# A change to a kernel

A Trainium2 kernel in Tile for eight cores. Each change is traced through the code before it is run; then its result is given, and at the end why.

## The inputs

From the reference program:

~~~python
D_MODEL = 1024
BATCH = 1
SEQ = 1024
DEPTH = 1
D_MIX = D_MODEL
M_HEADS = 4
M_DH = 96
M_W = M_HEADS * M_DH
M_CHUNK = 64
M_CONV = 4
A_HEADS = 6
A_KV = 2
A_DH = 64
A_W = A_HEADS * A_DH
A_KVW = A_KV * A_DH
WINDOW = 128
S_HEADS = 4
S_DH = 64
S_W = S_HEADS * S_DH
S_BLOCK = 128
EPS = 1e-6
SPLITS = (M_W, M_W, M_HEADS, M_HEADS, M_W,
          A_W, A_KVW, A_KVW, A_W,
          S_W, S_W, S_W, S_W)
N_IN = int(sum(SPLITS))
OFFSETS = tuple(int(o) for o in np.cumsum(SPLITS)[:-1])
kernel_name = "hymba_style_mlstm_swa_stickbreak"
_drawn_inputs = setup_float32
def setup_float32(seed: int = 0) -> dict:
    key = jax.random.key(0)
    ks = jax.random.split(key, 20)
    nrm = jax.random.normal
    f32 = jnp.float32
    d = D_MODEL
    return {
        "x": nrm(ks[0], (BATCH, SEQ, d), f32),
        "c": nrm(ks[1], (BATCH, d), f32),
        "w_mod": nrm(ks[2], (DEPTH, d, 3 * d), f32) * (0.5 * d ** -0.5),
        "b_mod": nrm(ks[3], (DEPTH, 3 * d), f32) * 0.02,
        "g_pre": 1.0 + 0.05 * nrm(ks[4], (DEPTH, d), f32),
        "g_post": 1.0 + 0.05 * nrm(ks[5], (DEPTH, d), f32),
        "w_in": nrm(ks[6], (DEPTH, d, N_IN), f32) * d ** -0.5,
        "m_conv_w": nrm(ks[7], (DEPTH, M_CONV, M_W), f32) * M_CONV ** -0.5,
        "m_conv_b": nrm(ks[8], (DEPTH, M_W), f32) * 0.02,
        "m_wq": nrm(ks[9], (DEPTH, M_HEADS, M_DH, M_DH), f32) * M_DH ** -0.5,
        "m_wk": nrm(ks[10], (DEPTH, M_HEADS, M_DH, M_DH), f32) * M_DH ** -0.5,
        "m_b_i": nrm(ks[11], (DEPTH, M_HEADS), f32) * 0.1,
        "m_b_f": 3.0 + 0.5 * nrm(ks[12], (DEPTH, M_HEADS), f32),
        "m_norm_g": 1.0 + 0.05 * nrm(ks[13], (DEPTH, M_W), f32),
        "m_skip": 1.0 + 0.05 * nrm(ks[14], (DEPTH, M_W), f32),
        "a_sinks": nrm(ks[15], (DEPTH, A_HEADS), f32) * 0.5,
        "w_out": nrm(ks[16], (DEPTH, D_MIX, d), f32) * D_MIX ** -0.5,
    }
def setup_float32(seed=0):
    import zlib
    import numpy as np
    out = dict(_drawn_inputs(seed))
    spreads = {}
    factors = {'g_post': 3.543,
     'm_conv_b': 7.75,
     'm_b_i': 200.0,
     'm_norm_g': 5.603,
     'm_skip': 8.0,
     'a_sinks': 140.601}
    for name, (base, spread) in spreads.items():
        noise = np.random.default_rng([zlib.crc32(name.encode()), seed]).standard_normal(out[name].shape)
        drawn = base * np.exp(spread * noise) if base else spread * noise
        out[name] = __import__('jax').numpy.asarray(drawn.astype(out[name].dtype))
    for name, factor in factors.items():
        out[name] = (out[name] * factor).astype(out[name].dtype)
    return out
def setup_inputs():
    return {k: jnp.asarray(v).astype(jnp.bfloat16) for k, v in setup_float32(0).items()}
~~~

## The kernel

This version passes the check below. Parts that the changes do not touch are left out, as marked.

~~~python
import numpy as np
import ml_dtypes
import concourse.bass as bass
from concourse import masks
from concourse import mybir
from concourse.libnrt import PhysicalAddress, logical_to_physical_core_id
from concourse.kernels.custom_comms.operand import get_peer_info
BF = mybir.dt.bfloat16
F32 = mybir.dt.float32
ALU = mybir.AluOpType
ACTF = mybir.ActivationFunctionType
AX = mybir.AxisListType
CORES = ("core_a", "core_b", "hbm")
GROUPS = [list(range(8))]
EPS = 1e-6
SLOPES = [2.0 ** (-8.0 * (n + 1) / 6.0) for n in range(6)]
O_MU, O_MV, O_MI, O_MZ = 0, 384, 768, 776
O_AQ, O_AK, O_AV, O_AZ = 1160, 1544, 1672, 1800
O_SQ, O_SK, O_SV, O_SZ = 2184, 2440, 2696, 2952
def input_shard_spec():
    return {
        "w_mod": (None, CORES, None),
        "c": (None, CORES),
    }
def _peer(arm, r):
    logical = arm.logical - arm.logical % 8 + r
    d = PhysicalAddress.from_phys(logical_to_physical_core_id(logical, arm.node_id_4), node_id=arm.node_id_4)
    mask = get_peer_info(arm.pa, d).peer_dma_mask
    return d, mask, bin(mask).count("1")
# ... lines 30 to 61 left out
def kernel(tc, ins, outs):
    nc = tc.nc
    V, A, P, T, SP = nc.vector, nc.scalar, nc.gpsimd, nc.tensor, nc.sync
# ... lines 65 to 70 left out
    with tc.sbuf_pool(name="sb", bufs=1) as sb, tc.psum_pool(name="ps", bufs=1) as pp:
        def tile(shape, dt, name, bufs=1, tag=None):
            return sb.tile(shape, dt, name=name, tag=tag or name, bufs=bufs)
        cnt = [0]
        def pst(shape, dt=F32, tag="mm", bufs=None):
            cnt[0] += 1
            return pp.tile(shape, dt, name=f"{tag}{cnt[0]}", tag=tag, bufs=bufs or {"mm": 2, "x": 5, "acc": 1}[tag])
        def after(b, a):
            b, a = getattr(b, "ins", b), getattr(a, "ins", a)
            tc.add_manual_dep(b, a.name, mybir.DependencyInfo(mybir.DependencyClass.NoSync, mybir.DependencyReason.DATA), reason="order")
            return b
        ms = tc.manual_schedule()
        ms.__enter__()
        zer = tile([128, 128], BF, "zer")
        zer5 = tile([128, 512], BF, "zer5")
        V.memset(zer5[:], 0.0)
        V.memset(zer[:], 0.0)
        xb2 = tile([128, 2, 1024], BF, "xb2")
        rowsA = tile([32, 128], BF, "rowsA")
        ident_ = tile([128, 128], BF, "ident_")
        ident = ident_[:]
        negones_ = tile([128, 128], BF, "negones_")
        negones = negones_[:]
        V.memset(negones, -1.0)
        rowsG = tile([8, 128], BF, "rowsG")
        r8 = lambda ap: ap.rearrange("o (j p) -> (o j) p", p=128)
        ccol = tile([128, 1], BF, "ccol")
        wm = tile([128, 3072], BF, "wm")
        wmv = ins["w_mod"][0]
        trin_ = tile([128, 128], BF, "trin_")
        trin = trin_[:]
        A.dma_start(out=ccol[:], in_=ins["c"].rearrange("o p -> p o"))
        A.dma_start(out=wm[:, 0:1024], in_=wmv[:, 0:1024])
        A.dma_start(out=wm[:, 1024:2048], in_=wmv[:, 1024:2048])
        A.preload_act_table_set("silu_and_others")
        P.dma_start(out=rowsA[8:32], in_=r8(ins["b_mod"]))
        P.dma_start(out=rowsA[0:8], in_=r8(ins["g_pre"]))
        masks.make_identity(nc, ident)
        rowsB = tile([28, 96], BF, "rowsB")
        P.dma_start(out=rowsB[0:16], in_=ins["m_conv_w"][0].rearrange("k (g c) -> (k g) c", c=96))
        P.dma_start(out=rowsB[16:20], in_=ins["m_conv_b"].rearrange("o (g c) -> (o g) c", c=96))
        P.dma_start(out=rowsB[20:24], in_=ins["m_norm_g"].rearrange("o (g c) -> (o g) c", c=96))
        P.dma_start(out=rowsB[24:28], in_=ins["m_skip"].rearrange("o (g c) -> (o g) c", c=96))
        P.dma_start(out=rowsG[:], in_=r8(ins["g_post"]))
        wi = ins["w_in"][0].rearrange("(k p) c -> p k c", p=128)
        bulk = []
        late = []
        def loads2():
            held = late[1:]
            late.clear()
            for args in held:
                bulk_dma(*args)
        def bulk_dma(o, i, depth=680000):
            if late:
                late.append((o, i, depth))
                return
            size = 2 if o.dtype == BF else 4
            for n_ in o.shape:
                size *= n_
            d = SP.dma_start(out=o, in_=i)
            ahead = 0
            for d0, s0 in reversed(bulk):
                if ahead >= depth:
                    tc.add_manual_dep(d.ins, d0.ins.name, mybir.DependencyInfo(mybir.DependencyClass.Sync, mybir.DependencyReason.DATA), reason="bulk depth")
                    break
                ahead += s0
            bulk.append((d, size))
        def xload(b, who):
            xv = ins["x"][0, bass.ds(who * 128, 128)].rearrange("(t h) d -> h t d", h=2)
            for hh in range(2):
                bulk_dma(xb2[64 * hh:64 * hh + 64, b], xv[hh])
        xload(1, pid)
        xload(0, prv)
        def wload(name, c0, n, parts=2):
            w = tile([128, 8, n], BF, name)
            st = 8 // parts
            for a in range(parts):
                bulk_dma(w[:, st * a:st * a + st], wi[:, st * a:st * a + st, c0:c0 + n])
            return w
        bif = tile([128, 2, 4], BF, "bif")
        wG = wload("wG", O_MI, 8, 1)
        wS = wload("wS", O_SQ, 512, 8)
        flg = tile([128, 1], F32, "flg")
        bulk_dma(flg[:], tabs["flg"][bass.ds(nz, 1)].rearrange("o p c -> (o p) c"))
        f8 = tile([8, 144], F32, "f8")
        bulk_dma(f8[:], tabs["f8"][:, :])
        ident8, stril8, ones8 = f8[:, 0:8], f8[:, 8:16], f8[:, 16:144]
        erow = f8[:, 16:144]
        perm = tile([128, 128], F32, "perm")
        bulk_dma(perm[:], tabs["perm"][:, :])
        wMu = wload("wMu", O_MU, 384, 4)
        wqk = tile([96, 2, 4, 96], BF, "wqk")
        bulk_dma(wqk[:, 0], ins["m_wq"][0].rearrange("g d e -> d g e"))
        bulk_dma(wqk[:, 1], ins["m_wk"][0].rearrange("g d e -> d g e"))
        wMv = wload("wMn", O_MV, 384, 4)
        relt = tile([128, 256], BF, "relt")
        bulk_dma(relt[:], tabs["relt"][bass.ds(nz, 1)].rearrange("o p c -> (o p) c"))
        snk = tile([128, 6], BF, "snk")
        bulk_dma(snk[:], ins["a_sinks"][0:1, :].partition_broadcast(128).rearrange("p o f -> p (o f)"))
        mmask = tile([128, 2, 128], BF, "mmask")
        bulk_dma(mmask[:], tabs["mmask"][bass.ds(h, 1)].rearrange("o p (b t) -> (o p) b t", b=2))
        wA = wload("wA", O_AQ, 640, 4)
        wSv = wload("wSv", O_SV, 256, 2)
        bulk_dma(wm[:, 2048:3072], wmv[:, 2048:3072])
        wZm = wload("wZm", O_MZ, 384, 4)
        wZs = wload("wZs", O_SZ, 256, 2)
        wZa = wload("wZa", O_AZ, 384, 4)
        smask = tile([128, 4, 128], BF, "smask")
        bulk_dma(smask[:], tabs["smask"][bass.ds(h, 1)].rearrange("o p (b t) -> (o p) b t", b=4))
        bulk_dma(trin, tabs["trin"][:, :])
        wo = ins["w_out"][0]
        wo_as = tile([128, 5, 1024], BF, "wo_as")
        wo_m = tile([96, 4, 1024], BF, "wo_m")
        wov = wo[384:1024].rearrange("(b p) d -> p b d", p=128)
        wov2 = wo[0:384].rearrange("(g p) d -> p g d", p=96)
        for b in range(5):
            bulk_dma(wo_as[:, b:b + 1], wov[:, b:b + 1], 200000)
        late.append(None)
        for gg in range(4):
            bulk_dma(wo_m[:, gg:gg + 1], wov2[:, gg:gg + 1], 200000)
        mhalf = tile([128, 4], F32, "mhalf")
        V.memset(mhalf[:], -0.5)
        gmod = tile([128, 8], F32, "gmod")
        epsc = tile([128, 1], F32, "epsc")
        V.memset(epsc[:], EPS)
        onesr = tile([128, 128], F32, "onesr")
        V.memset(onesr[:], 1.0)
        onesb = tile([128, 128], BF, "onesb")
        V.memset(onesb[:], 1.0)
        vMs = tile([128, 8, 97], BF, "vMs")
        V.memset(vMs[:, :, 96:97], 1.0)
        moda = tile([128, 8, 16], F32, "moda")
        gMs, gMr = [tile([128, 8, 2], F32, n) for n in ("gMs", "gMr")]
        qkMs, qkMr = [tile([96, 8, 192], BF, n) for n in ("qkMs", "qkMr")]
        vMr = tile([128, 8, 97], BF, "vMr")
        qkSs, qkSr = [tile([64, 8, 192], BF, n) for n in ("qkSs", "qkSr")]
        vSs, vSr = [tile([128, 8, 40], F32, n) for n in ("vSs", "vSr")]
        ymS, ymr = [tile([96, 8, 64], BF, n) for n in ("ymS", "ymr")]
        ysS, ysr = [tile([128, 8, 64], BF, n) for n in ("ysS", "ysr")]
        shared = [moda, gMr, qkMr, vMr, qkSr, vSr, ymr, ysr]
        cc_ctx = tc.collective(replica_groups=GROUPS, shared_outs=[s_[:] for s_ in shared], sems=8)
        cc = cc_ctx.__enter__()
        def coll(k, out_ap, in_ap, **pat):
            inc = cc.remote_dma_broadcast_einops(out_ap, in_ap, remote_sem=cc.sems[k], **pat)
            trig = cc.last_trigger
            cc.wait_inc(cc.sems[k], inc, acquire=[out_ap])
            return trig
        A2A = dict(rearrange="R p S f -> S p R f")
        S = {}
        def keep_warm(n, tag="acc"):
            if S.get("live") is not None:
                live = S["live"]
                for _ in range(n):
                    T.matmul(live, zer[:], zer5[:, 0:live.shape[1]], start=False, stop=False, skip_group_check=True)
                return
            warm = pst([128, 512], tag=tag)
            for _ in range(n):
                T.matmul(warm[:], zer[:], zer5[:], start=True, stop=True, skip_group_check=True)
        keep_warm(6)
        A.activation(ccol[:], ccol[:], ACTF.Silu)
        A.preload_act_table_set("natural_log_exp_and_others")
        tps = pst([128, 32], BF)
        T.transpose(tps[:], rowsA[:], ident[0:32, 0:32])
        colA = tile([128, 32], F32, "colA")
        V.tensor_copy(colA[:], tps[:])
        V.tensor_scalar(colA[:, 8:32], colA[:, 8:32], 0.125, None, ALU.mult)
        V.tensor_scalar(colA[:, 16:24], colA[:, 16:24], 0.125, None, ALU.add)
        mps = pst([128, 16])
        for j in range(16):
            T.matmul(mps[:, j:j + 1], wm[:, 128 * j:128 * (j + 1)], ccol[:], start=True, stop=True)
        junk = tile([128, 1024], BF, "junk")
        ssx = tile([128, 3], F32, "ssx")
        rx = tile([128, 2], F32, "rx")
        xn = tile([128, 2, 1024], BF, "xn")
        KD = 5
        xo = [pst([128, KD, 128], BF, tag="x"), pst([128, 8 - KD, 128], BF, tag="x")]
        tl = {1: [xo[k // KD][:, k % KD] for k in range(8)]}
        modm = tile([128, 16], F32, "modm")
        hT = tile([128, 8, 2, 128], BF, "hT")
        gs = tile([128, 8], F32, "gs")
        modf = tile([128, 16], F32, "modf")
        def norm1(b):
            if b == 0:
                A.activation(junk[:], xb2[:, b], ACTF.Square, accum_out=ssx[:, b:b + 1])
            else:
                A.activation(junk[:, 0:640], xb2[:, b, 0:640], ACTF.Square, accum_out=ssx[:, b:b + 1])
                V.scalar_tensor_tensor(junk[:, 640:1024], xb2[:, b, 640:1024], 1.0, xb2[:, b, 640:1024], ALU.mult, ALU.mult, accum_out=ssx[:, 2:3])
                V.tensor_tensor(ssx[:, b:b + 1], ssx[:, b:b + 1], ssx[:, 2:3], ALU.add)
            A.activation(rx[:, b:b + 1], ssx[:, b:b + 1], ACTF.Ln, bias=epsc[:], scale=1.0 / 1024)
            A.activation(rx[:, b:b + 1], rx[:, b:b + 1], ACTF.Exp, scale=-0.5)
        def norm2(b):
            V.tensor_scalar(xn[:, b], xb2[:, b], rx[:, b:b + 1], None, ALU.mult)
        def norm3(b, tiles):
            for k in range(8):
                T.transpose(tiles[k], xn[:, b, 128 * k:128 * (k + 1)], ident)
        def modulate(b, tiles, ks, act):
            for k in ks:
                if act:
                    A.activation(hT[:, k, b], tiles[k], ACTF.Identity, bias=modf[:, k:k + 1], scale=gs[:, k:k + 1])
                else:
                    V.tensor_scalar(hT[:, k, b], tiles[k], gs[:, k:k + 1], modf[:, k:k + 1], ALU.mult, ALU.add)
        V.tensor_tensor(modm[:], mps[:], colA[:, 8:24], ALU.add)
        norm1(1)
        tpb = pst([96, 28], BF)
        T.transpose(tpb[:], rowsB[:], ident[0:28, 0:28])
        tpg = pst([128, 8], BF)
        T.transpose(tpg[:], rowsG[:], ident[0:8, 0:8])
        keep_warm(2)
        cdiag = tile([96, 4, 4, 96], BF, "cdiag")
        def cdiags(gg):
            P.tensor_tensor(cdiag[:, gg], ident[0:96, 0:96].unsqueeze(1).to_broadcast([96, 4, 96]), cw[:, gg].unsqueeze(2).to_broadcast([96, 4, 96]), ALU.mult)
        coll(0, moda[:], modm[:], repeat="R p f -> S p R f")
        P.dma_start(out=bif[:, 0], in_=ins["m_b_i"][0:1, :].partition_broadcast(128).rearrange("p o f -> p (o f)"))
        P.dma_start(out=bif[:, 1], in_=ins["m_b_f"][0:1, :].partition_broadcast(128).rearrange("p o f -> p (o f)"))
        V.tensor_scalar(xn[:, 1], xb2[:, 1], rx[:, 1:2], None, ALU.mult)
        colB = tile([96, 28], F32, "colB")
        V.tensor_copy(colB[:], tpb[:])
        V.tensor_scalar(colB[:, 20:24], colB[:, 20:24], 0.5, None, ALU.mult)
        V.tensor_scalar(colB[:, 24:28], colB[:, 24:28], 0.25, None, ALU.mult)
        cw = colB[:, 0:16].rearrange("p (k g) -> p g k", k=4)
        colG = tile([128, 8], BF, "colG")
        V.tensor_copy(colG[:], tpg[:])
        norm3(1, tl[1])
        norm1(0)
        cdiags(0)
        keep_warm(5)
        V.tensor_reduce(modf[:], moda[:].rearrange("p r f -> p f r"), AX.X, ALU.add)
        V.tensor_tensor(gs[:], modf[:, 8:16], colA[:, 0:8], ALU.mult)
        modulate(1, tl[1], range(0, KD), False)
        modulate(1, tl[1], range(KD, 8), True)
        def proj(ps, lhs, rhs):
            for k in range(8):
                T.matmul(ps, lhs(k), rhs(k), start=(k == 0), stop=(k == 7))
# ... lines 304 to 307 left out
        def prev_t():
            xp = [pst([128, KD, 128], BF, tag="x"), pst([128, 8 - KD, 128], BF, tag="x")]
            tl[0] = [xp[k // KD][:, k % KD] for k in range(8)]
            norm3(0, tl[0])
        def g_proj():
            psg = pst([128, 8])
            proj(psg[:], own, lambda k: wG[:, k])
            gsrc = psg[:].rearrange("p (q g) -> p g q", q=2).unsqueeze(2).to_broadcast([128, 4, 2, 2])
            bsrc = bif[:].rearrange("p q g -> p g q").unsqueeze(2).to_broadcast([128, 4, 2, 2])
            V.tensor_tensor(gh(gMs[:]), gsrc, bsrc, ALU.add)
            coll(1, gMr[:], gMs[:], **A2A)
        def mv_proj():
            S["n"] = psn = pst([128, 384])
            proj(psn[:], own, lambda k: wMv[:, k])
        def mv_evict():
            A.copy(gh(vMs[:])[:, :, 0, 0:96], S["n"][:].rearrange("p (g w) -> p g w", g=4))
        def hu_own():
            V.tensor_copy(hU[:, :, :, 2:66], hT[:, :, 1].rearrange("p k (q t) -> p k q t", q=2))
        def prev_d():
            modulate(0, tl[0], range(0, KD), False)
        def prev_a():
            modulate(0, tl[0], range(KD, 8), True)
        def hu_halo():
            V.tensor_scalar(hU[:, :, :, 0:2], hT[:, :, 0].rearrange("p k (q t) -> p k q t", q=2)[:, :, :, 62:64], flg[:], None, ALU.mult)
        qkv = qkSs[:].rearrange("p (b e h) f -> p b e h f", e=2, h=2)
        def sq_proj():
            S["sq"] = psq_ = pst([128, 2, 128], tag="x")
            for b in range(2):
                proj(psq_[:, b], lambda k: wS[:, k, 128 * b:128 * b + 128], own)
        def sk_proj():
            S["sk"] = psk_ = pst([128, 2, 128], tag="x")
            for b in range(2):
                proj(psk_[:, b], lambda k: wS[:, k, 256 + 128 * b:256 + 128 * b + 128], own)
        def sq_evict():
            for e in range(2):
                rows = slice(64 * e, 64 * e + 64)
                A.copy(qkv[:, :, e, :, 128:192], S["sq"][rows].rearrange("p b (h t) -> p b h t", h=2))
        def sk_evict():
            for e in range(2):
                rows = slice(64 * e, 64 * e + 64)
                V.tensor_scalar(qkv[:, :, e, 0, 0:128], S["sk"][rows], 0.125, None, ALU.mult)
            V.tensor_copy(gh(qkSs[:])[:, :, 1, 0:128], gh(qkSs[:])[:, :, 0, 0:128])
            coll(4, qkSr[:], qkSs[:], **A2A)
        def sv_proj():
            S["sv"] = psv = pst([128, 256])
            proj(psv[:], own, lambda k: wSv[:, k])
        def sv_evict():
            A.copy(gh(vSs[:, :, 0:32].bitcast(BF)), S["sv"][:].rearrange("p (g w) -> p g w", g=4).unsqueeze(2).to_broadcast([128, 4, 2, 64]))
            coll(5, vSr[:], vSs[:], **A2A)
        def g_gate():
            gps = pst([128, 8])
            for j in range(8):
                T.matmul(gps[:, j:j + 1], wm[:, 2048 + 128 * j:2048 + 128 * (j + 1)], ccol[:], start=True, stop=True)
            V.tensor_tensor(vSs[:, :, 32:40], gps[:].unsqueeze(1).to_broadcast([128, 8, 8]), colA[:, 24:32].unsqueeze(1).to_broadcast([128, 8, 8]), ALU.add)
        NP = 4
        PW = 1024 // NP
        zts = [tile([128, 7, PW], BF, f"zt{q}", tag=("wS", "zt1", "zt2", "zt3")[q]) for q in range(NP)]
        yf = tile([8, 128], F32, "yf")
        yc = tile([8, 128], F32, "yc")
# ... lines 367 to 381 left out
        def gate0():
            S["g"] = gps = pst([8, 2, 128])
            for q in range(2):
                T.matmul(gps[:, q], gMr[:, :, q], perm[:], start=True, stop=True)
        def gate1():
            gps = S["g"]
            A.activation(yc[:], gps[:, 1], ACTF.Exp, scale=-1.0)
            A.activation(yc[:], yc[:], ACTF.Ln, bias=1.0)
            V.tensor_scalar(yf[:], gps[:, 1], -1.0, None, ALU.mult)
            V.tensor_copy(li[:], gps[:, 0])
            V.memset(msc[:, 0:1], 0.0)
        def gate2():
            V.scalar_tensor_tensor(nlf[:], yf[:], 40.0, yc[:], ALU.max, ALU.min)
            V.tensor_tensor_scan(nB[:], ones8, nlf[:], 0.0, ALU.mult, ALU.add)
            ops_ = pst([8, 1])
            T.matmul(ops_[:], stril8, nB[:, 127:128], start=True, stop=True)
            V.scalar_tensor_tensor(av_[:], nB[:], ops_[:], li[:], ALU.add, ALU.add)
            V.tensor_tensor_scan(Mg[:], ones8, av_[:], -1e30, ALU.mult, ALU.max)
            V.tensor_scalar(nBh[:], half_t(nB[:]), ops_[:], None, ALU.add)
        def gate3():
            mps1 = pst([1, 8])
            T.matmul(mps1[:], Mg[:, 127:128], ident8, start=True, stop=True)
            V.tensor_tensor_scan(msc[:, 1:9], ones8[0:1, 0:8], mps1[:], 0.0, ALU.mult, ALU.max)
        def gate4():
            mps2 = pst([8, 1])
            T.matmul(mps2[:], msc[:, 0:8], onesr[0:1, 0:1], start=True, stop=True)
            V.tensor_scalar(Mh[:], half_t(Mg[:]), mps2[:], None, ALU.max)
            V.tensor_tensor(mm_[:], Mh[:], nBh[:], ALU.subtract)
        def gate_b():
            V.tensor_tensor(blk[:], Mh[:].unsqueeze(1).to_broadcast([8, 8, 64]), ident8.unsqueeze(2).to_broadcast([8, 8, 64]), ALU.mult)
        def gate5():
            mrp = pst([128, 8, 64], tag="x")
            T.matmul(mrp[:].rearrange("p r t -> p (r t)"), erow[:, 0:128], blk[:].rearrange("p r t -> p (r t)"), start=True, stop=True)
            aps = pst([128, 16], tag="x")
            for q in range(2):
                T.matmul(aps[64 * q:64 * q + 64, 0:8], av_[:].rearrange("r (t q) -> r q t", q=2)[:, q], ident8, start=True, stop=True)
                T.matmul(aps[64 * q:64 * q + 64, 8:12], mm_[:], ident8.rearrange("k (i q) -> k q i", q=2)[:, q], start=True, stop=True)
            A.copy(Mrow[:].rearrange("p i t -> p (i t)"), mrp[:].rearrange("p r t -> p (r t)"))
            V.tensor_copy(acol[:], aps[:, 0:12])
            V.tensor_scalar(emn[:], acol[:, 8:12], -1.0, 40.0, ALU.mult, ALU.min)
        def gate6():
            for b in range(2):
                V.scalar_tensor_tensor(argd[:, b], Mrow[:], -1.0, mmask[:, b].unsqueeze(1).to_broadcast([128, 4, 128]), ALU.mult, ALU.add)
        uT = tile([96, 4, 3, 66], BF, "uT")
        cu = tile([96, 4, 128], BF, "cu")
        cue = tile([96, 4, 128], F32, "cue")
        U = {}
        def u_head(gg):
            if gg % 2 == 0:
                U[gg // 2] = pst([96, 2, 2, 66], tag="x")
            proj(U[gg // 2][:, gg % 2], lambda k: wMu[:, k, 96 * gg:96 * gg + 96], lambda k: hU[:, k])
        def u_evict(b):
            A.copy(uT[:, 2 * b:2 * b + 2, 0:2], U[b][:])
        def u_shift():
            V.tensor_copy(uT[:, :, 2, 0:65], uT[:, :, 0, 1:66])
        def conv(b):
            if b == 0:
                U["c"] = psc = pst([96, 4, 128])
                T.matmul(psc[:], rowsB[:], ident[0:28, 16:20].unsqueeze(2).to_broadcast([28, 4, 128]), start=True, stop=False, skip_group_check=True)
            psc = U["c"]
            for gg in (2 * b, 2 * b + 1):
                for kk in range(4):
                    o = 2 + (kk - 3) // 2
                    c = (kk + 1) % 2
                    T.matmul(psc[:, gg], cdiag[:, gg, kk], uT[:, gg, c:c + 2, o:o + 64], start=False, stop=(kk == 3), skip_group_check=True)
        def conv_act():
            A.activation(cue[:], U["c"][:], ACTF.Tanh, scale=0.5)
        def conv_fin():
            V.scalar_tensor_tensor(cu[:], cue[:], 1.0, U["c"][:], ALU.add, ALU.mult)
        def qk_mm():
            U["q"] = pst([96, 4, 128], tag="x")
            U["k"] = pst([96, 4, 128], tag="x")
            for gg in range(4):
                T.matmul(U["q"][:, gg], wqk[:, 0, gg], cu[:, gg], start=True, stop=True)
            for gg in range(4):
                T.matmul(U["k"][:, gg], wqk[:, 1, gg], cu[:, gg], start=True, stop=True)
        def qk_evict():
            A.activation(gh(qkMs[:])[:, :, :, 128:192], U["q"][:].rearrange("p g (h t) -> p g h t", h=2), ACTF.Identity, scale=float(0.5 * 96 ** -0.5))
        def qk_evict2():
            V.tensor_scalar(gh(qkMs[:])[:, :, 0, 0:128], U["k"][:], 0.5, None, ALU.mult)
            V.tensor_copy(gh(qkMs[:])[:, :, 1, 0:128], gh(qkMs[:])[:, :, 0, 0:128])
            coll(3, qkMr[:], qkMs[:], **A2A)
        LAY = (
# ... lines 465 to 470 left out
        OFF = {7: (0, 128), 6: (128, 128), 5: (256, 256), 4: (512, 256), 2: (768, 384), 3: (1152, 384), 1: (1536, 512), 0: (2048, 512)}
        WHERE = {}
# ... lines 473 to 479 left out
        X = {}
# ... lines 481 to 483 left out
        def st_z(b):
            X[b] = x_ = pst([128, 512], tag="x")
            if b == 0:
                T.matmul(x_[:], ident, smask[:].rearrange("p b t -> p (b t)"), start=True, stop=False, skip_group_check=True)
            for j, o, c, n in LAY[b]:
                T.matmul(x_[:, o:o + n], qkSr[:, j, 0:128], qkSr[:, c // 64:(c + n) // 64, 128:192], start=(b > 0 and o == 0), stop=False, skip_group_check=True)
                if b > 0 and c == 128 * (j // 2):
                    T.matmul(x_[:, o:o + 128], ident, smask[:, 1 - j % 2], start=False, stop=False, skip_group_check=True)
        def st_sp(b):
            A.activation(spb[:, 512 * b:512 * b + 512], X[b][:], ACTF.Softplus)
        def suffix_mm(j, lhs, rhs, c0):
            for b, o, c, n in WHERE[j]:
                lo = max(c, c0)
                if lo < c + n:
                    T.matmul(X[b][:, o + lo - c:o + n], lhs, rhs[:, lo - c0:c + n - c0], start=False, stop=False, skip_group_check=True)
# ... lines 499 to 520 left out
        def st_acc(gi):
            if gi == 0:
                V.tensor_tensor(p76[:], spt[7], spt[6], ALU.add)
            elif gi == 1:
                V.tensor_tensor(accs[:, 0, 256:512], spt[5], spt[4], ALU.add)
                V.tensor_tensor(accs[:, 0, 384:512], accs[:, 0, 384:512], p76[:], ALU.add)
            else:
                V.tensor_tensor(accs[:, 1, 128:512], spt[3], spt[2], ALU.add)
                V.tensor_tensor(accs[:, 1, 256:512], accs[:, 1, 256:512], accs[:, 0, 256:512], ALU.add)
        def st_a(b):
            A.activation(atb[:, 512 * b:512 * b + 512], X[b][:], ACTF.Exp)
        def st_v(gi):
            if gi == 0:
                S["av"] = pst([128, 512], tag="acc")
                S["live"] = S["av"][:]
            for j in ((7, 6, 5, 4), (3, 2), (1, 0))[gi]:
                T.matmul(S["av"][:, 128 * (j // 2):512], vS2[:, j].rearrange("p d c -> p (d c)"), att[j], start=(j == 7), stop=(j == 0), skip_group_check=True)
            if gi == 2:
                S["live"] = None
        def tab_sp():
            A.preload_act_table_set("softplus")
        def tab_exp():
            A.preload_act_table_set("exp_and_others")
        def vm_send():
            V.tensor_copy(gh(vMs[:])[:, :, 1, 0:96], gh(vMs[:])[:, :, 0, 0:96])
            coll(2, vMr[:], vMs[:], **A2A)
        def zt_clear(q):
            P.memset(zts[q][:], 0.0)
        def st_vdup():
            P.tensor_copy(vS2[:], vSr[:, :, 0:32].bitcast(BF).unsqueeze(2).to_broadcast([128, 8, 2, 64]))
        def st_out():
            A.activation(ysS[:].rearrange("p r t -> p (r t)"), S["av"][:], ACTF.Copy, scale=0.5)
            coll(7, ysr[:], ysS[:], **A2A)
# ... lines 554 to 559 left out
        def ml_d(j):
            S["D", j] = D = tile([128, 128], BF, f"D{j}")
            A.activation(D[:], argd[:, j % 2, j // 2], ACTF.Exp, bias=acol[:, j:j + 1])
        def ml_f(i):
            if i == 0:
                V.tensor_tensor(ec[:].rearrange("p (i b) -> p i b", b=2), acol[:, 0:6].rearrange("p (i b) -> p i b", b=2), Mrow[:, 1:4, 0:1].to_broadcast([128, 3, 2]), ALU.subtract)
                A.activation(ec[:], ec[:], ACTF.Exp)
            n = 384 - 128 * i
            S["F", i] = F = tile([128, n], F32, f"F{i}")
            A.activation(F[:], Mrow[:].rearrange("p i t -> p (i t)")[:, 512 - n:512], ACTF.Exp, bias=Mrow[:, i + 1, 0:1], scale=-1.0)
        def ml_p(j):
            i = j // 2
            c0 = 128 * i
            n = 512 - c0
            ps = pst([128, 512], tag="x")
            T.matmul(ps[:, 0:n], qkMr[:, j, 0:128], qkMr[:, c0 // 64:8, 128:192], start=True, stop=True)
            Pm[j] = tile([128, 512], BF, f"Pm{j}")
            V.tensor_tensor(Pm[j][:, c0:c0 + 128], ps[:, 0:128], S["D", j][:], ALU.mult)
            if n > 128:
                V.scalar_tensor_tensor(Pm[j][:, c0 + 128:512], ps[:, 128:n], ec[:, j:j + 1], S["F", i][:], ALU.mult, ALU.mult)
        def ml_num(i):
            if i == 0:
                S["num"] = pst([128, 4, 97], tag="acc")
                S["live"] = S["num"][:].rearrange("p i c -> p (i c)")
            num = S["num"]
            for j in range(2 * i + 2):
                T.matmul(num[:, i], Pm[j][:, 128 * i:128 * i + 128], vMr[:, j], start=(i == 0 and j == 0), stop=(j == 2 * i + 1), skip_group_check=True)
            if i == 3:
                S["live"] = None
        def ml_norm():
            num = S["num"]
            A.activation(jk2[:], num[:, :, 0:96], ACTF.Square)
            V.tensor_reduce(ssm[:], jk2[:], AX.X, ALU.add)
        def ml_norm2():
            num = S["num"]
            V.tensor_copy(dab[:], num[:, :, 96])
            V.scalar_tensor_tensor(dab[:], dab[:], -1.0, dab[:], ALU.mult, ALU.max)
            V.tensor_tensor(dab[:], dab[:], emn[:], ALU.max)
            V.tensor_tensor(dab[:], dab[:], dab[:], ALU.mult)
            V.tensor_scalar(dab[:], dab[:], EPS, None, ALU.mult)
        def ml_norm3():
            V.scalar_tensor_tensor(ssm[:], ssm[:], 1.0 / 96, dab[:], ALU.mult, ALU.add)
            P.tensor_tensor(ssm[:], ssm[:], mhalf[:, 0:4], ALU.pow)
        def ml_out():
            V.tensor_tensor(hn[:], S["num"][:, :, 0:96], ssm[:].unsqueeze(2).to_broadcast([128, 4, 96]), ALU.mult)
        def ml_out2():
            hps = pst([96, 4, 128], BF)
            for i in range(4):
                T.transpose(hps[:, i], hn[:, i], ident)
            V.tensor_copy(ymS[:].rearrange("p r t -> p (r t)"), hps[:].rearrange("p i t -> p (i t)"))
            coll(6, ymr[:], ymS[:], **A2A)
        qA = tile([128, 3, 128], BF, "qA")
        kA = tile([128, 2, 256], BF, "kA")
        avN = tile([128, 2, 128], BF, "avN")
        snf = tile([128, 6], F32, "snf")
        Sf = tile([128, 6, 256], F32, "Sf", tag="wMu")
        mx = tile([128, 6], F32, "mx")
        sbias = tile([128, 6, 256], F32, "sbias")
        ngm = tile([128, 6], F32, "ngm")
        es = tile([128, 6], F32, "es")
        Pa = tile([128, 6, 256], BF, "Pa")
        sums = tile([128, 6], F32, "sums")
        PT = tile([128, 6, 2, 128], BF, "PT", tag="wSv")
        ya = tile([128, 3, 128], BF, "ya")
        def sw_q():
            S["swq"] = psq = pst([128, 3, 128])
            for b in range(3):
                proj(psq[:, b], lambda k: wA[:, k, 128 * b:128 * b + 128], own)
        def sw_qe():
            A.activation(qA[:], S["swq"][:], ACTF.Identity, scale=0.125)
        def sw_k():
            S["swk"] = psk = pst([128, 256])
            proj(psk[:], lambda k: wA[:, k, 384:512], both)
        def sw_ke():
            for kv in range(2):
                V.tensor_copy(kA[64 * kv:64 * kv + 64, kv], S["swk"][64 * kv:64 * kv + 64])
            for kv in range(2):
                P.tensor_copy(kA[64 - 64 * kv:128 - 64 * kv, kv], kA[64 * kv:64 * kv + 64, kv])
        def sw_v():
            S["swv"] = psav = pst([128, 2, 128])
            for b in range(2):
                proj(psav[:, b], lambda k: hT[:, k, b], lambda k: wA[:, k, 512:640])
        def sw_ve():
            A.activation(avN[:], S["swv"][:], ACTF.Copy, scale=0.5)
        def sw_s(n):
            b, e = n // 2, n % 2
            ps = pst([128, 256], tag="x")
            rows = slice(64 * e, 64 * e + 64)
            T.matmul(ps[:], qA[rows, b], kA[rows, n // 3], start=True, stop=True)
            V.tensor_tensor_reduce(Sf[:, n], ps[:], sbias[:, n], 1.0, snf[:, n:n + 1], ALU.add, ALU.max, mx[:, n:n + 1])
        def sw_b(n):
            P.tensor_scalar(sbias[:, n], relt[:], float(-SLOPES[n]), None, ALU.mult)
        def sw_max0():
            V.tensor_copy(snf[:], snk[:])
        def sw_max2():
            V.tensor_scalar(ngm[:], mx[:], -1.0, None, ALU.mult)
            V.tensor_tensor(es[:], snf[:], mx[:], ALU.subtract)
        def sw_e(a):
            for n in range(3 * a, 3 * a + 3):
                A.activation(Pa[:, n], Sf[:, n], ACTF.Exp, bias=ngm[:, n:n + 1], accum_out=sums[:, n:n + 1])
            if a:
                A.activation(es[:], es[:], ACTF.Exp)
        def sw_n():
            V.tensor_tensor(sums[:], sums[:], es[:], ALU.add)
            V.reciprocal(sums[:], sums[:])
        def sw_t(b):
            S["tp", b] = tp = pst([128, 2, 2, 128], BF)
            for e in range(2):
                for kb in range(2):
                    T.transpose(tp[:, e, kb], Pa[:, 2 * b + e, 128 * kb:128 * kb + 128], ident)
        def sw_te(b):
            V.tensor_copy(PT[:, 2 * b:2 * b + 2], S["tp", b][:])
        yan = tile([128, 6, 64], BF, "yan")
        def sw_v2():
            psa = pst([128, 6, 64])
            for n in range(6):
                kv = n // 3
                for kb in range(2):
                    T.matmul(psa[:, n], PT[:, n, kb], avN[:, kb, 64 * kv:64 * kv + 64], start=(kb == 0), stop=(kb == 1))
            S["psa"] = psa
        def sw_y():
            V.tensor_tensor(yan[:], S["psa"][:], sums[:].unsqueeze(2).to_broadcast([128, 6, 64]), ALU.mult)
        def sw_o():
            S["ya"] = psb = pst([128, 3, 128], BF)
            for b in range(3):
                T.transpose(psb[:, b], yan[:, 2 * b:2 * b + 2].rearrange("p n d -> p (n d)"), ident)
        zM = tile([96, 4, 128], BF, "zM")
        zA = tile([128, 3, 128], BF, "zA")
        zS = tile([128, 2, 128], BF, "zS")
        skc = tile([96, 4, 128], BF, "skc")
        ymt = tile([96, 4, 128], F32, "ymt")
        ym = tile([96, 4, 128], BF, "ym")
        ys = tile([128, 2, 128], BF, "ys")
        def z_proj(name, shape, w, n, m, blocks=None):
            if name not in S:
                S[name] = pst(shape, tag="x")
            ps = S[name]
            for b in blocks or range(n):
                proj(ps[:, b], lambda k: w[:, k, m * b:m * b + m], own)
        def z_act(name, shape):
            S[name, "e"] = e = tile(shape, F32, name + "e")
            A.activation(e[:], S[name][:], ACTF.Tanh, scale=0.5)
        def z_fin(name, z):
            V.scalar_tensor_tensor(z[:], S[name, "e"][:], 1.0, S[name][:], ALU.add, ALU.mult)
        def sk_pre():
            P.tensor_tensor(skc[:], cu[:], colB[:, 24:28].unsqueeze(2).to_broadcast([96, 4, 128]), ALU.mult)
        def ya_fin():
            V.tensor_tensor(ya[:], S["ya"][:], zA[:], ALU.mult)
        def emn_exp():
            A.activation(emn[:], emn[:], ACTF.Exp)
        def ym_pre():
            for g in range(4):
                V.scalar_tensor_tensor(ymt[:, g], ymr[:, 2 * g:2 * g + 2].rearrange("p h t -> p (h t)"), colB[:, 20 + g:21 + g], skc[:, g], ALU.mult, ALU.add)
        def ym_fin():
            V.tensor_tensor(ym[:], ymt[:], zM[:], ALU.mult)
        def ys_fin():
            for e in range(2):
                rows = slice(64 * e, 64 * e + 64)
                yv = ysr[rows].rearrange("p (b e h) t -> p b e h t", e=2, h=2)[:, :, e]
                V.tensor_tensor(ys[rows].rearrange("p b (h t) -> p b h t", h=2), yv, zS[rows].rearrange("p b (h t) -> p b h t", h=2), ALU.mult)
        ggc = tile([128, 8], F32, "ggc")
        ggr = tile([128, 1024], F32, "ggr")
        ggd = tc.dram_tile([1024], F32, name="ggd")
        def gg_pre():
            V.tensor_reduce(gmod[:], vSr[:, :, 32:40].rearrange("p r f -> p f r"), AX.X, ALU.add)
            P.tensor_tensor(ggc[:], gmod[:], colG[:], ALU.mult)
        def gg_dma():
            SP.dma_start(out=ggd[:].rearrange("(j p) -> p j", p=128), in_=ggc[:])
            SP.dma_start(out=ggr[:], in_=ggd[:].unsqueeze(0).partition_broadcast(128).rearrange("p o f -> p (o f)"))
        fin = tile([128, 1024], BF, "fin")
        so = tile([128, 3], F32, "so")
        ro = tile([128, 1], F32, "ro")
        yg = tile([128, 1024], F32, "yg", tag="wm")
        first = [True, True]
        def o_alloc():
            S["po"] = [pst([128, 512], tag="x") for _ in range(2)]
        def out_mm(items, halves, last):
            po = S["po"]
            for half in halves:
                for n_, (l, r) in enumerate(items):
                    T.matmul(po[half][:], l, r[:, 512 * half:512 * half + 512], start=first[half], stop=(last and n_ == len(items) - 1), skip_group_check=True)
                    first[half] = False
        def o_m(halves=(0, 1), last=False):
            out_mm([(ym[:, gg], wo_m[:, gg]) for gg in range(4)], halves, last)
        def o_s(halves=(0, 1), last=False):
            out_mm([(ys[:, b], wo_as[:, 3 + b]) for b in range(2)], halves, last)
        def o_a(halves=(0, 1), last=False):
            out_mm([(ya[:, b], wo_as[:, b]) for b in range(3)], halves, last)
        def zM_proj(a):
            z_proj("zM", [96, 4, 128], wZm, 4, 96, (2 * a, 2 * a + 1))
        def zS_proj():
            z_proj("zS", [128, 2, 128], wZs, 2, 128)
        def zA_proj():
            z_proj("zA", [128, 3, 128], wZa, 3, 128)
        def zM_act():
            z_act("zM", [96, 4, 128])
        def zS_act():
            z_act("zS", [128, 2, 128])
        def zA_act():
            z_act("zA", [128, 3, 128])
        def zM_fin():
            z_fin("zM", zM)
        def zS_fin():
            z_fin("zS", zS)
        def zA_fin():
            z_fin("zA", zA)
        sq_proj()
        norm2(0)
        hu_own()
        g_proj()
        cdiags(1)
        prev_t()
        prev_d()
        prev_a()
        hu_halo()
        sk_proj()
        sq_evict()
        sk_evict()
        gate0()
        gate1()
        tab_exp()
        u_head(0)
        cdiags(3)
        u_head(1)
        cdiags(2)
        u_evict(0)
        gate2()
        u_head(2)
        gate3()
        u_head(3)
        u_evict(1)
        u_shift()
        keep_warm(1)
        sw_b(4)
        conv(0)
        sw_b(5)
        sw_b(2)
        gate4()
        gate_b()
        sw_b(0)
        sw_b(1)
        sw_b(3)
        conv(1)
        mv_proj()
        conv_act()
        mv_evict()
        conv_fin()
        qk_mm()
        qk_evict()
        qk_evict2()
        vm_send()
        gate5()
        gate6()
        sw_k()
        sw_ke()
        sw_max0()
        sw_q()
        sw_qe()
        ml_f(0)
        sw_s(2)
        emn_exp()
        ml_d(0)
        ml_d(1)
        sw_s(0)
        sw_s(1)
        zt_clear(1)
        zt_clear(0)
        zt_clear(3)
        g_gate()
        sv_proj()
        sw_s(4)
        sv_evict()
        sw_s(5)
        sw_s(3)
        zt_clear(2)
        ml_f(1)
        ml_d(2)
        ml_d(3)
        ml_p(0)
        sw_max2()
        ml_p(1)
        ml_d(4)
        sw_e(0)
        ml_p(2)
        ml_d(5)
        sw_v()
        sw_ve()
        ml_d(7)
        ml_f(2)
        ml_p(3)
        ml_d(6)
        zS_proj()
        sw_t(0)
        ml_num(0)
        gg_pre()
        gg_dma()
        loads2()
        zS_act()
        ml_p(5)
        sw_te(0)
        zA_proj()
        zA_act()
        ml_p(4)
        ml_num(1)
        sw_e(1)
        tab_sp()
        zA_fin()
        ml_p(6)
        ml_p(7)
        zS_fin()
        ml_num(2)
        ml_num(3)
        sw_n()
        sw_t(1)
        sw_te(1)
        ml_norm2()
        ml_norm()
        ml_norm3()
        st_vdup()
        sk_pre()
        st_z(0)
        st_sp(0)
        st_z(1)
        st_sp(1)
        st_z(2)
        st_z(3)
        st_sp(2)
        st_sp(3)
        st_z(4)
        st_sp(4)
        tab_exp()
        st_acc(0)
        st_acc(1)
        st_acc(2)
        st_t(0)
        st_t(1)
        st_a(0)
        st_t(2)
        st_a(1)
        st_a(2)
        st_t(3)
        ml_out()
        ml_out2()
        st_a(3)
        st_t(4)
        st_a(4)
        sw_t(2)
        sw_te(2)
        sw_v2()
        sw_y()
        st_v(0)
        zM_proj(0)
        sw_o()
        st_v(1)
        st_v(2)
        st_out()
        ya_fin()
        zM_proj(1)
        ym_pre()
        zM_act()
        zM_fin()
        ym_fin()
        ys_fin()
        o_alloc()
        o_a((0, 1))
        o_m()
        o_s((0,), True)
        po = S["po"]
        A.preload_act_table_set("natural_log_exp_and_others")
        o_s((1,), True)
        A.activation(junk[:, 0:512], po[0][:], ACTF.Square, scale=1.0 / 32, accum_out=so[:, 0:1])
        V.tensor_scalar(so[:, 2:3], so[:, 0:1], EPS, None, ALU.add)
        V.tensor_tensor(yg[:, 0:512], po[0][:], ggr[:, 0:512], ALU.mult)
        A.activation(junk[:, 512:1024], po[1][:], ACTF.Square, scale=1.0 / 32, accum_out=so[:, 1:2])
        A.activation(ro[:], so[:, 1:2], ACTF.Ln, bias=so[:, 2:3])
        A.activation(ro[:], ro[:], ACTF.Exp, scale=-0.5)
        V.tensor_tensor(yg[:, 512:1024], po[1][:], ggr[:, 512:1024], ALU.mult)
        for q in range(NP):
            cs = slice(PW * q, PW * q + PW)
            V.scalar_tensor_tensor(fin[:, cs], yg[:, cs], ro[:], xb2[:, 1, cs], ALU.mult, ALU.add)
        cc_ctx.__exit__(None, None, None)
        ms.__exit__(None, None, None)
        with tc.collective(replica_groups=GROUPS, shared_outs=[z_[:] for z_ in zts], sems=NP) as cf:
            for arm in tc.SwitchCoreId([mybir.EngineType.Pool], n=128):
                r = arm.logical % 8
                if r != 0:
                    d, mask, _ = _peer(arm, 0)
                    for q in range(NP):
                        cf.remote_dma(zts[q][:, r - 1], fin[:, PW * q:PW * q + PW], remote_sem=cf.sems[q], pid=d.pnc, routing_id=d.rid, dma_engine_mask=mask)
                else:
                    cf.wait_entry_barrier(synchronizes=[])
                    total = sum(_peer(arm, q)[2] for q in range(1, 8))
                    for q in range(NP):
                        cf.wait_inc(cf.sems[q], total, acquire=[zts[q][:]])
        ov = out[0].rearrange("(r t h) d -> h t r d", r=8, h=2)
        SP.dma_start(out=ov[0][:, 0], in_=fin[0:64])
        A.dma_start(out=ov[1][:, 0], in_=fin[64:128])
        for q in range(NP):
            cs = slice(PW * q, PW * q + PW)
            SP.dma_start(out=ov[0][:, 1:8, cs], in_=zts[q][0:64])
            A.dma_start(out=ov[1][:, 1:8, cs], in_=zts[q][64:128])
~~~

## The check

Each version is built for the chip and then run in the instruction-level simulator with its race detector on. The run must end, and the outputs must be finite and agree with the reference within bounds. A version can fail by a data race, a semaphore race, a deadlock, NaN or inf, wrong values, a read of memory that it has not written, or a refusal by the build. The simulator fills memory that was never written with NaN and refuses most reads of bytes that still belong to an earlier tile. Tile gives a tile its slot at its first write; tiles of one tag take their slots in the order in which the code first writes them, while other ready work may be reordered; a deadlock over slots is found when the kernel is built.

## Change 1, to the kernel above

~~~diff
--- before.py
+++ after.py
@@ -180,14 +180,16 @@
         bulk_dma(trin, tabs["trin"][:, :])
         wo = ins["w_out"][0]
         wo_as = tile([128, 5, 1024], BF, "wo_as")
-        wo_m = tile([96, 4, 1024], BF, "wo_m")
+        wo_m = tile([128, 3, 1024], BF, "wo_m")
         wov = wo[384:1024].rearrange("(b p) d -> p b d", p=128)
-        wov2 = wo[0:384].rearrange("(g p) d -> p g d", p=96)
+        wov2 = wo[0:288].rearrange("(g p) d -> p g d", p=96)
+        wov3 = wo[288:384].rearrange("(g p) d -> p g d", p=32)
         for b in range(5):
             bulk_dma(wo_as[:, b:b + 1], wov[:, b:b + 1], 200000)
         late.append(None)
-        for gg in range(4):
-            bulk_dma(wo_m[:, gg:gg + 1], wov2[:, gg:gg + 1], 200000)
+        for gg in range(3):
+            bulk_dma(wo_m[0:96, gg:gg + 1], wov2[:, gg:gg + 1], 200000)
+        bulk_dma(wo_m[96:128], wov3, 200000)
         mhalf = tile([128, 4], F32, "mhalf")
         V.memset(mhalf[:], -0.5)
         gmod = tile([128, 8], F32, "gmod")
@@ -683,12 +685,13 @@
             S["ya"] = psb = pst([128, 3, 128], BF)
             for b in range(3):
                 T.transpose(psb[:, b], yan[:, 2 * b:2 * b + 2].rearrange("p n d -> p (n d)"), ident)
-        zM = tile([96, 4, 128], BF, "zM")
+        zM = tile([128, 3, 128], BF, "zM")
+        wZp = tile([128, 8, 3, 128], BF, "wZp", tag="wMn")
         zA = tile([128, 3, 128], BF, "zA")
         zS = tile([128, 2, 128], BF, "zS")
         skc = tile([96, 4, 128], BF, "skc")
-        ymt = tile([96, 4, 128], F32, "ymt")
-        ym = tile([96, 4, 128], BF, "ym")
+        ymt = tile([128, 3, 128], F32, "ymt")
+        ym = tile([128, 3, 128], BF, "ym")
         ys = tile([128, 2, 128], BF, "ys")
         def z_proj(name, shape, w, n, m, blocks=None):
             if name not in S:
@@ -708,8 +711,12 @@
         def emn_exp():
             A.activation(emn[:], emn[:], ACTF.Exp)
         def ym_pre():
-            for g in range(4):
-                V.scalar_tensor_tensor(ymt[:, g], ymr[:, 2 * g:2 * g + 2].rearrange("p h t -> p (h t)"), colB[:, 20 + g:21 + g], skc[:, g], ALU.mult, ALU.add)
+            yv = ymr[:].rearrange("p (g h) t -> p g (h t)", h=2)
+            for g in range(3):
+                V.scalar_tensor_tensor(ymt[0:96, g], yv[:, g], colB[:, 20 + g:21 + g], skc[:, g], ALU.mult, ALU.add)
+            for g in range(3):
+                rows = slice(32 * g, 32 * g + 32)
+                V.scalar_tensor_tensor(ymt[96:128, g], yv[rows, 3], colB[rows, 23:24], skc[rows, 3], ALU.mult, ALU.add)
         def ym_fin():
             V.tensor_tensor(ym[:], ymt[:], zM[:], ALU.mult)
         def ys_fin():
@@ -740,19 +747,22 @@
                     T.matmul(po[half][:], l, r[:, 512 * half:512 * half + 512], start=first[half], stop=(last and n_ == len(items) - 1), skip_group_check=True)
                     first[half] = False
         def o_m(halves=(0, 1), last=False):
-            out_mm([(ym[:, gg], wo_m[:, gg]) for gg in range(4)], halves, last)
+            out_mm([(ym[:, gg], wo_m[:, gg]) for gg in range(3)], halves, last)
         def o_s(halves=(0, 1), last=False):
             out_mm([(ys[:, b], wo_as[:, 3 + b]) for b in range(2)], halves, last)
         def o_a(halves=(0, 1), last=False):
             out_mm([(ya[:, b], wo_as[:, b]) for b in range(3)], halves, last)
+        def zM_pack():
+            P.tensor_copy(wZp[:, :, :, 0:96], wZm[:, :, 0:288].rearrange("p k (g c) -> p k g c", g=3))
+            P.tensor_copy(wZp[:, :, :, 96:128], wZm[:, :, 288:384].rearrange("p k (g c) -> p k g c", g=3))
         def zM_proj(a):
-            z_proj("zM", [96, 4, 128], wZm, 4, 96, (2 * a, 2 * a + 1))
+            z_proj("zM", [128, 3, 128], wZp[:].rearrange("p k g c -> p k (g c)"), 3, 128, ((0,), (1, 2))[a])
         def zS_proj():
             z_proj("zS", [128, 2, 128], wZs, 2, 128)
         def zA_proj():
             z_proj("zA", [128, 3, 128], wZa, 3, 128)
         def zM_act():
-            z_act("zM", [96, 4, 128])
+            z_act("zM", [128, 3, 128])
         def zS_act():
             z_act("zS", [128, 2, 128])
         def zA_act():
@@ -789,12 +799,11 @@
         u_head(3)
         u_evict(1)
         u_shift()
-        keep_warm(1)
         sw_b(4)
+        sw_b(2)
+        gate4()
         conv(0)
         sw_b(5)
-        sw_b(2)
-        gate4()
         gate_b()
         sw_b(0)
         sw_b(1)
@@ -809,22 +818,21 @@
         qk_evict2()
         vm_send()
         gate5()
+        sw_max0()
         gate6()
         sw_k()
         sw_ke()
-        sw_max0()
         sw_q()
         sw_qe()
         ml_f(0)
+        zt_clear(3)
         sw_s(2)
         emn_exp()
         ml_d(0)
         ml_d(1)
         sw_s(0)
         sw_s(1)
-        zt_clear(1)
         zt_clear(0)
-        zt_clear(3)
         g_gate()
         sv_proj()
         sw_s(4)
@@ -833,6 +841,7 @@
         sw_s(3)
         zt_clear(2)
         ml_f(1)
+        zt_clear(1)
         ml_d(2)
         ml_d(3)
         ml_p(0)
@@ -843,7 +852,6 @@
         ml_p(2)
         ml_d(5)
         sw_v()
-        sw_ve()
         ml_d(7)
         ml_f(2)
         ml_p(3)
@@ -853,11 +861,13 @@
         ml_num(0)
         gg_pre()
         gg_dma()
+        zM_pack()
         loads2()
         zS_act()
         ml_p(5)
         sw_te(0)
         zA_proj()
+        sw_ve()
         zA_act()
         ml_p(4)
         ml_num(1)
@@ -873,9 +883,9 @@
         sw_t(1)
         sw_te(1)
         ml_norm2()
+        st_vdup()
         ml_norm()
         ml_norm3()
-        st_vdup()
         sk_pre()
         st_z(0)
         st_sp(0)
@@ -918,8 +928,8 @@
         ym_pre()
         zM_act()
         zM_fin()
+        ys_fin()
         ym_fin()
-        ys_fin()
         o_alloc()
         o_a((0, 1))
         o_m()
~~~

### Trace

1. The hunks, in order.
 - `wo_m` becomes [128, 3, 1024]. It is filled by three DMAs of `wov2` (rows 0–287) into partitions 0:96 and one of `wov3` (rows 288–383) into 96:128.
 - `zM`, `ymt`, `ym` become [128, 3, 128]. A new `wZp` [128, 8, 3, 128] takes tag `"wMn"`.
 - `ym_pre` is rewritten with three 96-row and three 32-row operations.
 - `o_m` runs over 3 blocks. `zM_pack` is added on Pool. `zM_proj` and `zM_act` change shape and blocks.
 - Order: `keep_warm(1)` is dropped; `gate4` and `sw_b(2)` go before `conv(0)`; `sw_max0` goes before `gate6`; the `zt_clear` calls move; `sw_ve` moves after `zA_proj`; `zM_pack` goes after `gg_dma`; `st_vdup` goes before `ml_norm`; `ys_fin` goes before `ym_fin`.

2. Does the repacked weight DMA cover the tile with matching shapes? `wo[288:384].rearrange("(g p) d -> p g d", p=32)` gives [32, 3, 1024], and `wo_m[96:128]` is [32, 3, 1024]. Partition 96+p, block g holds row 288+32g+p: g=0 gives 288..319, g=2 gives 352..383. Partitions 0:96 get 96g+p for g=0..2, rows 0..287. All 384 rows sit in 128×3 places, once each. The later DMA dimensions step inside a partition on the SBUF side, so the Trainium skill's warning about later dimensions that step partitions is not met.

3. Does the deferred list still replay everything? `late.append(None)` makes `late` non-empty, so the four new calls append. `loads2` takes `late[1:]`, clears it, and issues four. Each is 196608 bytes (2·96·1024, and 2·32·3·1024), so the depth chain sees the old sizes. `loads2` precedes `o_m`, so the bytes are written before the matmul reads.

4. Who holds the `"wMn"` slot? `wMv = wload("wMn", ...)` makes a tile of 8·384 BF = 6144 bytes per partition. `wZp` is 8·3·128 BF, also 6144. `wMv` is read only in `mv_proj` in the printed lines, which stands well before `zM_pack`, so `wZp`'s first write waits for matmuls that depend on nothing in `zM_pack`. The left-out tile declarations cannot be checked for this tag; the verdict does not rest on them.

5. Is `wZp` written fully and correctly? Copy one: out `wZp[:, :, :, 0:96]` is [128, 8, 3, 96], in `wZm[:, :, 0:288]` split g=3, c=96. Copy two: out [128, 8, 3, 32], in columns 288:384 split g=3, c=32. Columns 0:96 plus 96:128 fill each 128 block. Both operands lie in SBUF and keep their partitions, so GpSimd may do it and each Q7 core works on its own rows. The partition dimension plus three free dimensions is the form `st_vdup` also has. `wZm` is filled by four bulk DMAs issued earlier on SP; Tile makes the copy wait for them.

6. Could Pool stall in a cycle at `zM_pack`? It waits for the `wZm` DMAs, issued on SP before `gg_dma`, `wo_as` and `loads2`. Their depth waits name earlier bulk DMAs only, and their tiles have tags that no earlier printed tile used. The PE reads it waits on (`mv_proj`) are earlier. Later Pool work (`st_vdup`, the `pow`, `sk_pre`) merely starts later. No edge returns.

7. Does the projection use the pack properly? `wZp[:].rearrange("p k g c -> p k (g c)")` merges adjacent columns. Block b takes `128b:128b+128`; outputs are `ps[:, b]` of 128×128. Calls are b=0, then b=1, 2. The PSUM tile is 3·128·4 = 1536 bytes, inside one 2 KiB bank. Each block's group of eight ends before the next `start`, so the bank-wide clear of bits that the Trainium skill's PSUM page describes discards no open sum; block 0's data stays. `(0,)` is truthy, so `blocks or range(n)` does not fall back. `zMe`, `zM` and the PSUM tile all have [128, 3, 128].

8. Is `ym_pre` legal and matched? `yv` is [96, 4, 128], with `yv[:, g]` joining slots 2g and 2g+1 as the old slice did. For g=0..2 it writes `ymt[0:96, g]`. For the tail, g=0 reads rows 0:32, g=1 32:64, g=2 64:96 of `yv[.,3]`, `colB[.,23:24]`, `skc[.,3]` and writes `ymt[96:128, g]`. Both SBUF tensor inputs and the pointer scalar start in the same quadrant, so the Trainium skill's Vector hang condition has no A instruction here. The output starts at 96 with 32 rows, staying in its quadrant. Channel 288+32g+p lands at partition 96+p, block g, the place used by `wZp` and `wo_m`. Column 23 is group 3 of the halved norm gains. Every element of `ymt` is written before `ym_fin` reads all 128 rows.

9. Output matmul: `ym[:, gg]` is [128, 128] and `wo_m[:, gg]` halves are [128, 512], contraction 128, gg=0..2. `o_a` opens each half and `o_s` closes it, so the shorter middle list carries no flag.

10. Does moving `gate4` upset the two `mm` slots? The order becomes ops_, mps1, mps2, psc, psn. `mps2` reuses ops_'s slot, whose last reader is the `nBh` operation in `gate2`; `psc` takes mps1's after the `msc` scan; `psn` takes mps2's after the `Mh` operation. All these Vector operations precede `conv_fin`, which releases `psc`. The `gate4` matmul needs `msc` from `gate3`, earlier. `gate_b` still follows `Mh`. The dropped `keep_warm(1)` wrote an `acc` tile that nobody read.

11. Does the late `sw_ve` starve `mm`? `psav` is held while `sw_t(0)` takes the second slot, freed earlier by `g_gate` or `sv_evict`. The next `mm` request is `sw_t(1)`, after `sw_ve` and `sw_te(0)`. On ScalarE, `sw_ve` follows `zS_act`, which needs only `zS_proj`; no `mm` request lies between. `avN` is first read in `sw_v2`, much later.

12. Remaining moves. `sw_max0` still precedes `sw_s(2)`. `sbias` slices 2, 0, 1, 4, 5, 3 are all written before their reads. `zt_clear(0)` shares `wS`, last read by `sk_proj`. `zt_clear(1)` has its own tag and precedes the final collective. `st_vdup` needs only `vSr`, already awaited by `gg_pre`. `ys_fin` waits for collective 7, sent by `st_out` before it; `ym_fin` behind it feeds only `o_m`.

13. Space: `wo_m` shrinks by 2048 bytes per partition, `zM`, `ymt`, `ym`, `zMe` shrink too, and `wZp` reuses a slot. No growth.

14. No fault was found. The riskiest new access is `wZp` in the reused `"wMn"` slot, closed by `mv_proj` being the last printed reader of `wMv` and standing before `zM_pack`. The residual doubt is a hidden tile of that tag. The forecast is a pass.

Verdict before the run: it passes the check (chance of passing: 85 in 100).

### Result

The version passed the check.

## Why change 1 passed

A near version deadlocked:

~~~text
concourse.bass_interp.DeadlockException: Deadlock detected!
Tile wZp_451 (needed by I-851, InstTensorCopy from kernel.py::756) is waiting for a slot of tag 'wS' of pool 'sb' (bufs=1); all of that tag's slots are held by zt0_403.
If the tiles on a line above must be live at the same time, raise bufs= for their tag or give some of them another tag.
Core 0, ins I-852, InstTensorCopy from kernel.py::757 deadlocked waiting for instruction I-851, InstTensorCopy from kernel.py::756 to start in instruction I-852
Core 0, ins I-944, InstTensorCopy from kernel.py::552 deadlocked waiting for instruction I-852, InstTensorCopy from kernel.py::757 to start in instruction I-944
[cut]
~~~

From that version to this one:

~~~diff
--- before.py
+++ after.py
@@ -687,5 +687,5 @@
                 T.transpose(psb[:, b], yan[:, 2 * b:2 * b + 2].rearrange("p n d -> p (n d)"), ident)
         zM = tile([128, 3, 128], BF, "zM")
-        wZp = tile([128, 8, 3, 128], BF, "wZp", tag="wS")
+        wZp = tile([128, 8, 3, 128], BF, "wZp", tag="wMn")
         zA = tile([128, 3, 128], BF, "zA")
         zS = tile([128, 2, 128], BF, "zS")
~~~

The riskiest line is `wZp = tile([128, 8, 3, 128], BF, "wZp", tag="wMn")`, which puts a new tile in a one-slot tag. The deciding rule, from the message and the settled Tile behaviour, is that in a one-slot tag a tile's first write waits until the earlier tile of that tag is released. In `"wMn"` the earlier tile is `wMv`, 8·384·2 = 6144 bytes per partition, the same as `wZp` at 8·3·128·2. Its printed reader is `proj(psn[:], own, lambda k: wMv[:, k])` in `mv_proj()`, called well before `zM_pack()`, and nothing in that release depends on `wZp`.

The near version differed only in `tag="wS"`. There `zt0`, written by `zt_clear(0)` before `zM_pack()`, held the slot, as the message says. `zt0` is read by the output DMAs at the end, after the final collective, which needs `fin`; `fin` needs `o_m()`, `zM` and so `wZp`. So I-851 waited for a release that lay behind itself. I-852 and I-944, likely the copy in `st_vdup()`, queued behind it. That deadlock was found at build, so no program reached a chip.

The packed layout also agrees: block g, position 96+p is channel 288+32g+p, where the position is a column of the block in `wZp` and a partition in `ymt` and `wo_m`.

The trace in hindsight. The forecast was right. Step 4 decided it: `wMv` is last read, in the printed lines, by `mv_proj`, before `zM_pack`. Step 6 adds that no wait returns to Pool. Recounted: 6144 bytes for both tiles, 196608 per `wo_m` load, 1536 bytes of PSUM for the `zM` projection, 2048 bytes saved on `wo_m`. Step 4 openly left the hidden declarations of the `"wMn"` tag unchecked; the pass settles that no hidden tile blocks the slot. Step 12's "`st_vdup` needs only `vSr`" rests on left-out lines, since the declaration of `vS2` is not printed; the pass shows that no wait of `st_vdup` deadlocks.

To carry over. When a change gives a new tile an existing one-slot tag, find every tile of that tag first written before it, and check that the last access of each can finish without anything the new tile feeds and without anything queued behind the new tile's first write.
